# A change to a kernel

A Trainium2 kernel in raw Bass. Each change is traced through the code before it is run; then its result is given, and at the end why.

## The inputs

From the reference program:

~~~python
D_MODEL = 1024
BATCH = 1
SEQ = 256
DEPTH = 2
N_A_LAYERS = DEPTH // 2
N_B_LAYERS = DEPTH - N_A_LAYERS
HEAD_DIM = 64
MIX_WIDTH = D_MODEL
MAIN_WIDTH = 3 * MIX_WIDTH // 4
MEM_WIDTH = MIX_WIDTH // 4
CONV_CH = MAIN_WIDTH
CONV_K = 3
N_FOX_HEADS = MAIN_WIDTH // HEAD_DIM
FOX_WIDTH = N_FOX_HEADS * HEAD_DIM
N_MEM_HEADS = MEM_WIDTH // HEAD_DIM
N_MEM = 256
Q_BLOCK = 128
PEER_HEADS = 8
PEER_NKEYS = 128
PEER_N = PEER_NKEYS * PEER_NKEYS
PEER_DKEY = 256
PEER_HALF = PEER_DKEY // 2
PEER_TOPK = 16
PEER_CHUNK = 128
EPS = 1e-6
kernel_name = "yoco_shortconv_fox_memxattn_peer"
_drawn_inputs = setup_inputs
def setup_inputs(seed: int = 0) -> dict:
    key = jax.random.key(seed)
    ks = jax.random.split(key, 20)
    f32 = jnp.float32
    d = D_MODEL
    def nrm(k, shape, scale):
        return jax.random.normal(k, shape, f32) * scale
    def gain(k, shape):
        return 1.0 + 0.02 * jax.random.normal(k, shape, f32)
    return {
        "x": nrm(ks[0], (BATCH, SEQ, d), 1.0),
        "mem": nrm(ks[1], (BATCH, N_MEM, d), 1.0),
        "g_mix": gain(ks[2], (DEPTH, d)),
        "w_in_a": nrm(ks[3], (N_A_LAYERS, d, 3 * CONV_CH + MEM_WIDTH), d ** -0.5),
        "conv_w": nrm(ks[4], (N_A_LAYERS, CONV_K, CONV_CH), CONV_K ** -0.5),
        "w_in_b": nrm(ks[5], (N_B_LAYERS, d, FOX_WIDTH + MEM_WIDTH), d ** -0.5),
        "w_out": nrm(ks[6], (DEPTH, MIX_WIDTH, d), MIX_WIDTH ** -0.5),
        "g_mem": gain(ks[7], (DEPTH, d)),
        "w_mem_kv": nrm(ks[8], (DEPTH, d, 2 * MEM_WIDTH), d ** -0.5),
        "g_kv": gain(ks[9], (d,)),
        "w_kv": nrm(ks[10], (d, 2 * FOX_WIDTH + N_FOX_HEADS), d ** -0.5),
        "b_f": 2.0 + 0.1 * jax.random.normal(ks[11], (N_FOX_HEADS,), f32),
        "g_ffn": gain(ks[12], (DEPTH, d)),
        "peer_wq": nrm(ks[13], (DEPTH, d, PEER_HEADS * PEER_DKEY), d ** -0.5),
        "peer_keys": nrm(ks[14], (DEPTH, PEER_HEADS, 2, PEER_NKEYS, PEER_HALF), PEER_HALF ** -0.5),
        "peer_u": nrm(ks[15], (DEPTH, PEER_N, d), d ** -0.5),
        "peer_v": nrm(ks[16], (DEPTH, PEER_N, d), PEER_TOPK ** -0.5),
        "g_final": gain(ks[17], (d,)),
    }
def setup_inputs(seed=0):
    import zlib
    import numpy as np
    out = dict(_drawn_inputs(seed))
    spreads = {}
    factors = {'g_mem': 7.726, 'g_kv': 5.378, 'b_f': 4.577, 'g_final': 8.255, 'g_ffn': 3.56}
    for name, (base, spread) in spreads.items():
        noise = np.random.default_rng([zlib.crc32(name.encode()), seed]).standard_normal(out[name].shape)
        drawn = base * np.exp(spread * noise) if base else spread * noise
        out[name] = __import__('jax').numpy.asarray(drawn.astype(out[name].dtype))
    for name, factor in factors.items():
        out[name] = (out[name] * factor).astype(out[name].dtype)
    return out
~~~

## The kernel

This version passes the check below. Parts that the changes do not touch are left out, as marked.

~~~python
from contextlib import ExitStack
import concourse.bass as bass
from concourse import mybir
ALU = mybir.AluOpType
ACT = mybir.ActivationFunctionType
AX = mybir.AxisListType
F32 = mybir.dt.float32
U32 = mybir.dt.uint32
P = 128
D = 1024
KD = D // P
T = 256
NCH = T // P
DH = 64
CONV = 768
NB = CONV // P
NF = CONV // DH
CONV_K = 3
PC = 256
NPAIR = D // P
HEADS = 8
TOPK = 16
NKEY = 128
EPS = 1e-6
SCALE = DH ** -0.5
LOW = -3.0e38
G = 8
GROUPS = HEADS * TOPK // G
PHASES = 4
NT = 4
NT_START = 6
NW = 5
WARM_UP = 15
FOLDED = [7]
SUMMED = [s for s in range(G) if s not in FOLDED]
GP, GD = len(SUMMED), len(FOLDED)
LOOPED = GROUPS * PHASES - 2
BUSY = [*range(0, 4), *range(GROUPS, GROUPS + 10), *range(2 * GROUPS, 2 * GROUPS + 10)]
BUSY_FOLDED = [2, 5, 7]
LATE_FOLDED = {LOOPED: [1, 3, 5, 7], LOOPED + 1: [1, 3, 5, 6, 7]}
def folded(q):
    if not isinstance(q, int):
        return FOLDED
    return BUSY_FOLDED if q in BUSY else LATE_FOLDED.get(q, FOLDED)
def summed(q):
    return [s for s in range(G) if s not in folded(q)]
def counted(q, slots):
    if isinstance(q, int):
        return sum(len(slots(n)) for n in range(q))
    each, base = len(slots(LOOPED - 1)), GROUPS * (PHASES - 1) + 1
    more = counted(base, slots) - each * base
    return each * q + more
def folds_before(q):
    return counted(q, folded)
def sums_before(q):
    return counted(q, summed)
ROUTE_PARTS = 2
def attention_pairs(ph):
    return list(range(NB, NPAIR)) if ph < 2 else list(range(NPAIR))
def make_schedule():
    def attn(ph, *ks):
        return [("attn", ph, k) for k in ks]
    def out(ph, *cols):
        return [("out", ph, i) for i in cols]
    def conv(c, *parts):
        return [("in", c, int(p[1]), p[0]) for p in parts]
    def rms(*step):
        return ("rms", step)
    chunk0 = [*conv(0, "b0"), ("mem_k", 0), *conv(0, "u1"), ("in_q",), ("mem_v", 0), *attn(0, 0), *conv(0, "c1"),
              *attn(0, 1), *conv(0, "b1"), *attn(0, 2), *conv(0, "u2"), *attn(0, 3), *conv(0, "c2"), ("keys", 0),
              *conv(0, "b2"), *out(0, 0, 1, 2, 3)]
    chunk1 = [*conv(1, "b0", "u1", "c1"), *attn(1, 0), *conv(1, "b1"), *attn(1, 1), *conv(1, "u2"), *attn(1, 2, 3)]
    pe_start = [("consts",), rms("xnorm", 0), ("xnorm", 0), *conv(0, "u0"), rms("xnorm", 1), ("xnorm", 1),
                *conv(1, "u0"), rms("mem_rows", 0, 0), ("mem_rows", 0, 0),
                *conv(0, "c0"), rms("mem_rows", 0, 1), ("mem_rows", 0, 1), *chunk0, *conv(1, "c0"),
                rms("ffn", 0), ("ffn", 0), ("route", 0, 0), *chunk1]
    start = [("consts",), rms("xnorm", 0), ("xnorm", 0), rms("xnorm", 1), ("xnorm", 1), rms("mem_rows", 0, 0),
             *conv(0, "u0"), ("mem_rows", 0, 0), rms("mem_rows", 0, 1), *conv(1, "u0"), ("mem_rows", 0, 1),
             *conv(0, "c0"), *chunk0, rms("ffn", 0), ("ffn", 0), *conv(1, "c0"), ("route", 0, 0),
             *chunk1]
    side = {(ph, g): [] for ph in range(PHASES) for g in range(GROUPS)}
    side[0, 0] += [*conv(1, "c2", "b2"), ("route", 0, 1), *out(1, 0, 1)]
    side[0, 1] += [*out(1, 2, 3), rms("ffn", 1)]
    side[0, 2] += [("ffn", 1)]
    side[0, 5] += [("mem_rows", 1, 0)]
    side[0, 7] += [("mem_rows", 1, 1)]
    side[0, 1][0:0] = [("route", 0, 2)]
    for h in range(3, HEADS):
        side[0, 2 * h - 4] += [("route", 0, h)]
    for h in range(HEADS):
        side[0, (3, 5, 7, 9, 11, 12, 13, 14)[h]] += [("route", 1, h)]
    side[0, 4] += [rms("mem_rows", 1, 0)]
    side[0, 6] += [rms("mem_rows", 1, 1)]
    side[0, 12] += [("mem_k", 1)]
    side[0, 13] += [("mem_v", 1)]
    side[0, 14] += [("keys", 1)]
    for ph in (2, 3):
        c = ph - 2
        mix = {g: side[ph - 1, g] for g in range(GROUPS)}
        mix[0] += [rms("norm", c)]
        mix[1] += [("norm", c), ("k", c, 0), ("k", c, 1), ("k", c, 2)]
        mix[2] += [("v", c, 0), ("v", c, 1), ("v", c, 2), ("forget", c)]
        mix[3] += [("qf", c, 0), ("qf", c, 1), ("qf", c, 2), ("qf", c, 3)]
        mix[4] += attn(ph, 0, 1, 2)
        mix[5] += attn(ph, 3, 4)
        mix[6] += attn(ph, 5, 6)
        mix[7] += attn(ph, 7, 8)
        mix[8] += attn(ph, 9) + out(ph, 0, 1, 2, 3) + [rms("ffn", ph)]
        mix[9] += [("ffn", ph)]
    for h in range(7):
        side[1, 9 + h] += [("route", 2, h)]
        side[2, 9 + h] += [("route", 3, h)]
    side[2, 0] += [("route", 2, 7)]
    side[3, 0] += [("route", 3, 7), ("final", 0)]
    def queried(steps):
        return [x for s in steps for x in ([("query", *s[1:]), s] if s[0] == "route" else [s])]
    pe_start, start = queried(pe_start), queried(start)
    side[0, 0][0:0] = [("query", 0, 1)]
    for key in list(side):
        for step in [s for s in side[key] if s[0] == "route" and s != ("route", 0, 1)]:
            at = side[key].index(step)
            ffn = ("ffn", step[1])
            if step[1:] == (1, 0) or ffn not in side[key]:
                side[key].remove(step)
                side[key][0:0] = [step]
                side[group_before(*key)].append(("query", *step[1:]))
            else:
                side[key][at:at] = [("query", *step[1:])]
    return pe_start, start, side
def group_before(ph, g):
    return (ph, g - 1) if g else (ph - 1, GROUPS - 1)
PE_START, START, SIDE = make_schedule()
assert sorted(map(str, PE_START)) == sorted(map(str, START))
def step_tiles(step):
    kind = step[0]
    if kind == "consts":
        return [("gains",)]
    if kind == "xnorm":
        return [("xT", step[1], i) for i in range(2)]
    if kind == "keys":
        return [("key", step[1], i) for i in range(4)]
    if kind == "in":
        return [(step[3], *step[1:3])]
    if kind == "in_q":
        return [("qm",)]
    if kind == "mem_rows":
        return [("mT", *step[1:], i) for i in range(2)]
    if kind in ("mem_k", "mem_v"):
        return [("m" + kind[-1], step[1])]
    if kind == "norm":
        return [("nT", step[1], i) for i in range(2)]
    if kind in ("k", "v", "qf", "out"):
        return [step]
    if kind == "forget":
        return [("f", step[1]), ("cum", step[1])]
    if kind == "attn":
        _, ph, k = step
        n = len(attention_pairs(ph))
        return ([("lg", ph, k)] if k < n else []) + ([("pT", ph, k - 1)] if 1 <= k <= n else []) + \
               ([("y", ph, k - 2)] if k >= 2 else [])
    if kind == "ffn":
        return [("fT", step[1], i) for i in range(2)]
    if kind == "query":
        return [("q", *step[1:])]
    if kind == "route":
        return [("qT", *step[1:]), ("sc", *step[1:])]
    return []
STEPS = PE_START + [s for ph in range(PHASES) for g in range(GROUPS) for s in SIDE[ph, g]]
TILES = [t for s in STEPS for t in step_tiles(s)]
TILE = {t: n for n, t in enumerate(TILES)}
def place_tiles():
    bank, turn, last = {}, {}, [-1] * NT_START
    count = [0] * NT_START
    held = set()
    for n, t in enumerate(TILES):
        if t[0] in ("qT", "sc"):
            b = bank[t] = bank["q", t[1], t[2]]
            turn[t] = turn["q", t[1], t[2]]
            last[b] = n
            if t[0] == "sc":
                held.remove(b)
            continue
        open_banks = [i for i in range(NT_START if n < TILE["fT", 0, 0] else NT) if i not in held]
        b = min(open_banks, key=lambda i: last[i])
        bank[t], turn[t] = b, count[b]
        last[b] = n
        count[b] += 1
        if t[0] == "q":
            held.add(b)
    return bank, turn, count
BANK, TURN, USES = place_tiles()
NOW = [("route", 0, 0), ("route", 0, 1)]
ROUTES = [s[1:] for s in STEPS if s[0] == "route"]
assert ROUTES == [s[1:] for s in STEPS if s[0] == "query"]
LAST_ROUTE = {ph: [r for r in ROUTES if r[0] == ph][-1] for ph in range(PHASES)}
def piece_of(tile):
    kind = tile[0]
    if kind == "mT":
        return "mem", tile[1]
    if kind == "key":
        return "keys", tile[1]
    if kind == "out":
        return (kind, 0, tile[2]) if tile[1] < 2 else tile
    if kind == "q":
        return (kind, 0, tile[2]) if tile[1] < 2 else tile
    if kind in ("u", "c", "b"):
        return kind, tile[2]
    return tile if kind in ("mk", "mv", "qm", "k", "v", "qf") else None
LAST_USE = {}
for _t in TILES:
    if piece_of(_t):
        LAST_USE[piece_of(_t)] = _t
HELD = [("c", 0), ("b", 0), ("u", 1), ("c", 1), ("b", 1), ("u", 2), ("c", 2), ("b", 2)]
GUEST = ("q", 0, 1)
PIECES = [p for p in LAST_USE if p not in HELD and p != GUEST]
PIECE = {t: n for n, t in enumerate(PIECES)}
for _n in range(NW, len(PIECES)):
    assert TILE[LAST_USE[PIECES[_n - NW]]] < min(TILE[t] for t in TILES if piece_of(t) == PIECES[_n])
def trunk(nc, x, mem, g_mix, w_in_a, conv_w, w_in_b, w_out, g_mem, w_mem_kv, g_kv, w_kv, b_f, g_ffn,
          peer_wq, peer_keys, peer_u, peer_v, g_final, out):
    u_rows = peer_u.rearrange("l n d -> (l n) d")
    v_rows = peer_v.rearrange("l n d -> (l n) d")
    NEXP = peer_u.shape[1]
    def weight_source(key):
        kind = key[0]
        if kind == "mem":
            return mem[0].rearrange("(c p) d -> p c d", p=P)
        if kind == "keys":
            return peer_keys[key[1]].rearrange("h t n d -> n (h t) d")
        w, col = {
            "mk": lambda: (w_mem_kv[key[1]], 0),
            "mv": lambda: (w_mem_kv[key[1]], PC),
            "u": lambda: (w_in_a[0], PC * key[1]),
# ... lines 234 to 243 left out
    with ExitStack() as ctx:
        def sb(name, shape, dt=F32):
            return ctx.enter_context(nc.sbuf_tensor(name, shape, dt))
        def sem(name):
            return ctx.enter_context(nc.semaphore(name))
# ... lines 249 to 265 left out
        mvals = sb("mvals", [P, NCH, PC])
        keysT = sb("keysT", [P, 2 * HEADS, NKEY])
        q_rows = sb("q_rows", [P, PC])
        pq = sb("pq", [P, 2, P])
        prob = sb("prob", [P, 2, 2, T])
        probT = sb("probT", [P, 2, 4, P])
        diag = sb("diag", [P, 2 * G, P])
        TAIL = CONV_K - 1
        conv_buf = kv_buf[:, KD * T:]
        conv_in = conv_buf[:, 0:2 * (TAIL + P)].rearrange("p (j t) -> p j t", j=2)
        conv_u = conv_buf[:, 2 * (TAIL + P):2 * (TAIL + P + T)].rearrange("p (j t) -> p j t", j=2)
        conv_tail = conv_buf[:, 2 * (TAIL + P + T):2 * (TAIL + P + T) + NB * TAIL].rearrange("p (j t) -> p j t", j=NB)
        ident = sb("ident", [P, P])
        tri8 = sb("tri8", [P, T])
        causal = sb("causal", [P, P])
        iota16 = sb("iota16", [P, TOPK])
        gainT = sb("gainT", [P, 64])
        w_f = sb("w_f", [P, KD, NF])
        b_f_row = sb("b_f_row", [P, NF])
        logf = sb("logf", [P, NCH, NF])
        csum = sb("csum", [P, NF])
        fz = sb("fz", [P, 6, NF])
        dots = sb("dots", [P, 2 * G])
        gelus = sb("gelus", [P, 2 * G])
        idx_all = sb("idx_all", [P, 2 * HEADS * TOPK], U32)
        gates = sb("gates", [P, 2, HEADS * TOPK])
        stat = sb("stat", [P, 4])
        negmax = sb("negmax", [P, 2, 2])
        psumx = sb("psumx", [P, 2, 2])
        precip = sb("precip", [P, 2, 2])
        topv = sb("topv", [P, 2, TOPK])
        topi = sb("topi", [P, 2, TOPK], U32)
        topf = sb("topf", [P, 2, TOPK])
        rest = sb("rest", [P, 2, NKEY])
        cand = sb("cand", [P, 2, TOPK * TOPK])
        best = sb("best", [P, TOPK])
        bestpos = sb("bestpos", [P, TOPK], U32)
        poshl = sb("poshl", [P, 2, TOPK], U32)
        pick = cand[:, :, :].rearrange("p a n -> p (a n)").rearrange("p (a b) -> p a b", b=TOPK)
        picked = sb("picked", [P, 2, TOPK])
        gexp = sb("gexp", [P, TOPK])
        gstat = sb("gstat", [P, 3])
        GM, GMEM, GKV, CW = 0, 2 * KD, 4 * KD, 5 * KD
        NROW = CW + CONV_K * NB
        acc = ctx.enter_context(nc.psum_tensor("acc", [P, D], F32))
        xf = ctx.enter_context(nc.psum_tensor("xf", [P, D], F32))
        banks = [ctx.enter_context(nc.psum_tensor(f"tile{i}", [P, 512], F32)) for i in range(NT)]
        banks += [xf[:, 512 * i:512 * i + 512] for i in range(NT_START - NT)]
        x_landed = [sem(f"x_landed{i}") for i in range(NCH)]
        rows_landed = sem("rows_landed")
        wf_landed = sem("wf_landed")
        gain_row_landed = sem("gain_row_landed")
        w_landed = [sem(f"w_landed{i}") for i in range(NW)]
        held_landed = [sem(f"held_landed{i}") for i in range(len(HELD))]
        guest_landed = sem("guest_landed")
        u_landed = [sem(f"u_landed{i}") for i in range(G)]
        v_landed = [sem(f"v_landed{i}") for i in range(G)]
        consts_made = sem("consts_made")
        tile_filled = sem("tile_filled")
        tile_emptied = [sem(f"tile_emptied{i}") for i in range(NT_START)]
        xf_made = sem("xf_made")
        q_copied = sem("q_copied")
        pq_made = sem("pq_made")
        head_filled = sem("head_filled")
        v_added = sem("v_added")
        v_folded = sem("v_folded")
        dot_done = sem("dot_done")
        gelu_done = sem("gelu_done")
        diag_made = sem("diag_made")
        acc_read = sem("acc_read")
        dve_done = sem("dve_done")
        xn_made = sem("xn_made")
        ms_made = sem("ms_made")
        rms_made = sem("rms_made")
        xffn_made = sem("xffn_made")
        max_made = sem("max_made")
        exp_made = sem("exp_made")
        prob_made = sem("prob_made")
        best_made = sem("best_made")
        gexp_made = sem("gexp_made")
        idx_made = [sem(f"idx_made{i}") for i in range(2)]
        gate_made = [sem(f"gate_made{i}") for i in range(2)]
        table_loaded = sem("table_loaded")
        fabs_made = sem("fabs_made")
        fexp_made = sem("fexp_made")
        logf_made = sem("logf_made")
        act_done = sem("act_done")
        y_final = sem("y_final")
        out_stored = sem("out_stored")
        def bank(key):
            return banks[BANK[key]]
        def filled(eng, key):
            eng.wait_ge(tile_filled, TILE[key] + 1)
        def emptied(eng, key):
            eng.wait_ge(tile_emptied[BANK[key]], TURN[key] + 1)
        def empties(ins, key):
            ins.then_inc(tile_emptied[BANK[key]], 1)
        def piece(key):
            if key in HELD:
                n = HELD.index(key)
                ring = (u_ring, v_ring)[n // (G // 2)]
                at = 2 * (n % (G // 2))
                return ring[:, at:at + 2, :].rearrange("p a b -> p (a b)")
            if key == GUEST:
                return kv_buf[:, 0:KD * PC]
            return w_ring[:, PIECE[key] % NW, :]
        def piece_landed(eng, key):
            if key in HELD:
                eng.wait_ge(held_landed[HELD.index(key)], 16)
            elif key == GUEST:
                eng.wait_ge(guest_landed, 16)
            else:
                eng.wait_ge(w_landed[PIECE[key] % NW], 16 * (PIECE[key] // NW + 1))
        def heads_ready(ph, h):
            return HEADS * (ph // 2) + (HEADS if ph == 1 else h + 1)
        def rms_calls():
            n = {}
            for s in STEPS + [("final", 1)]:
                if s[0] == "rms":
                    n[s[1]] = len(n)
                elif s[0] == "final":
                    n[s] = len(n)
            return n
        RMS = rms_calls()
        XN = {}
        for s in STEPS:
            if s[0] == "xnorm":
                XN[s] = ("xT", s[1], 1)
            elif s[0] == "mem_rows":
                XN[s] = ("mT", *s[1:], 1)
            elif s[0] == "norm":
                XN[s] = ("nT", s[1], 1)
        XNPOS = {s: n for n, s in enumerate(XN)}
        PAIRS = [(ph, k) for ph in range(PHASES) for k in range(len(attention_pairs(ph)))]
        PAIR = {p: n for n, p in enumerate(PAIRS)}
        block = ctx.enter_context(nc.Block())
        @block.sync
        def _(sp):
            for c in range(NCH):
                sp.dma_start(xres[:, c, :], x[0, P * c:P * c + P, :]).then_inc(x_landed[c], 16)
            for at, src in ((GM, g_mix.rearrange("l (k p) -> (l k) p", p=P)),
                            (GMEM, g_mem.rearrange("l (k p) -> (l k) p", p=P)),
                            (GKV, g_kv.rearrange("(k p) -> k p", p=P)),
                            (CW, conv_w[0].rearrange("t (k p) -> (t k) p", p=P))):
                sp.dma_start(diag[at:at + src.shape[0], 0, :], src).then_inc(rows_landed, 16)
            def load_gain_row(src):
                sp.dma_start(gain_row[:, :], src.partition_broadcast(P)).then_inc(gain_row_landed, 16)
            for key in LAST_USE:
                src = weight_source(key)
                dst = piece(key).rearrange("p (a b) -> p a b", a=src.shape[1])
                if key in HELD:
                    sp.dma_start(dst, src).then_inc(held_landed[HELD.index(key)], 16)
                    continue
                if key == GUEST:
                    filled(sp, ("mv", 0))
                    sp.dma_start(dst, src).then_inc(guest_landed, 16)
                    continue
                n = PIECE[key]
                if n >= NW:
                    filled(sp, LAST_USE[PIECES[n - NW]])
                sp.dma_start(dst, src).then_inc(w_landed[n % NW], 16)
                if key == ("out", 0, 0):
                    load_gain_row(g_ffn[0])
                if key == ("mem", 1):
                    sp.dma_start(w_f[:, :, :], w_kv.rearrange("(k p) n -> p k n", p=P)[:, :, 2 * CONV:])\
                      .then_inc(wf_landed, 16)
                    sp.dma_start(b_f_row[:, :], b_f.partition_broadcast(P)).then_inc(wf_landed, 16)
                if key == ("q", 0, 4):
                    sp.wait_ge(xffn_made, 2)
                    load_gain_row(g_ffn[1])
            sp.wait_ge(xffn_made, PHASES)
            load_gain_row(g_final)
            for c in range(NCH):
                for n, half in enumerate((slice(0, D // 2), slice(D // 2, D))):
                    sp.wait_ge(y_final, 2 * c + n + 1)
                    sp.dma_start(out[0, P * c:P * c + P, half], xn[:, half]).then_inc(out_stored, 16)
            sp.wait_ge(out_stored, 32 * NCH)
        @block.gpsimd
        def _(pool):
            pool.memset(ident[:, :], 0.0).then_inc(consts_made, 1)
            pool.memset(tri8[:, :], -1.0 / SCALE).then_inc(consts_made, 1)
            pool.memset(causal[:, :], 0.0).then_inc(consts_made, 1)
            pool.iota(iota16[:, :], pattern=[[1, TOPK]], base=0, channel_multiplier=0,
                      allow_small_or_imprecise_dtypes=True).then_inc(consts_made, 1)
            pool.wait_ge(consts_made, 4)
            pool.affine_select(out=ident[:, :], in_=ident[:, :], compare_op=ALU.not_equal, fill=1.0, base=0,
                               pattern=[[-1, P]], channel_multiplier=1).then_inc(consts_made, 1)
            pool.affine_select(out=tri8[:, 0:P], in_=tri8[:, 0:P], compare_op=ALU.is_ge, fill=0.0, base=0,
                               pattern=[[1, P]], channel_multiplier=-1).then_inc(consts_made, 1)
            pool.affine_select(out=causal[:, :], in_=causal[:, :], compare_op=ALU.is_ge, fill=LOW, base=0,
                               pattern=[[-1, P]], channel_multiplier=1).then_inc(consts_made, 1)
            def gather(rows_, ring, q, s, landed):
                ph, g = divmod(q, GROUPS)
                col = (ph % 2) * P + G * g + s
                pool.indirect_dma_start(
                    ring[:, s, :], None, rows_[:, :],
                    bass.IndirectOffsetOnAxis(idx_all[:, col:col + 1], 0),
                    element_offset=(ph // 2) * NEXP * D).then_inc(landed[s], 16)
            def gather_u(q, s):
                ph, g = divmod(q, GROUPS)
                if s == 0:
                    pool.wait_ge(idx_made[ph % 2], heads_ready(ph, g // 2))
                if q:
                    pool.wait_ge(dot_done, G * (q - 1) + s + 1)
                else:
                    filled(pool, LAST_USE[HELD[s // 2]])
                gather(u_rows, u_ring, q, s, u_landed)
            def gather_v(q, s):
                if q == 0:
                    filled(pool, LAST_USE[HELD[(G + s) // 2]])
                elif s in folded(q - 1):
                    pool.wait_ge(v_folded, folds_before(q - 1) + folded(q - 1).index(s) + 1)
                else:
                    pool.wait_ge(v_added, sums_before(q - 1) + summed(q - 1).index(s) + 1)
                gather(v_rows, v_ring, q, s, v_landed)
            last = GROUPS * PHASES - 1
            for s in range(G):
                gather_u(0, s)
            for q in range(last):
                if q == last - 1:
                    for s in range(G):
                        gather_u(last, s)
                for s in range(G):
                    gather_v(q, s)
                    if q < last - 1:
                        gather_u(q + 1, s)
            for s in range(G):
                gather_v(last, s)
        @block.scalar
        def _(act):
            def group(q, par, ph, head):
                gate = gates[:, :, :].rearrange("p a n -> p (a n)")
                act.wait_ge(dot_done, G * q + G)
                act.wait_ge(gate_made[ph % 2], heads_ready(ph, head))
                if not (isinstance(q, int) and q < 2):
                    act.wait_ge(v_folded, folds_before(q - 1))
                act.activation(gelus[:, par * G:par * G + G], dots[:, par * G:par * G + G], ACT.Gelu)\
                   .then_inc(gelu_done, 1)
                act.wait_ge(gelu_done, q + 1)
                if not (isinstance(q, int) and q < 2):
                    act.wait_ge(v_added, sums_before(q - 1))
                col = (q % 32) * G if isinstance(q, int) else (q - 32) * G
                for s in range(G):
                    act.activation(gelus[:, par * G + s:par * G + s + 1], gelus[:, par * G + s:par * G + s + 1],
                                   ACT.Copy, scale=gate[:, col + s:col + s + 1]
                                   if isinstance(q, int) else gate[:, bass.ds(col + s, 1)])\
                       .then_inc(act_done, 1)
                act.wait_ge(act_done, G * q + G)
                for s in summed(q):
                    act.activation(diag[:, par * G + s, :], ident[:, :], ACT.Copy,
                                   scale=gelus[:, par * G + s:par * G + s + 1]).then_inc(diag_made, 1)
            def root(step):
                act.wait_ge(ms_made, RMS[step] + 1)
                act.activation(stat[:, 1:2], stat[:, 0:1], ACT.Sqrt).then_inc(rms_made, 1)
            def copy_tile(key, dst, src):
                filled(act, key)
                empties(act.activation(dst, src, ACT.Copy), key)
            def side(step):
                kind = step[0]
                if kind in ("rms", "final"):
                    root(step[1] if kind == "rms" else step)
                elif kind == "keys":
                    if step[1]:
                        filled(act, ("sc", *LAST_ROUTE[1]))
                    for i in range(4):
                        copy_tile(("key", step[1], i), keysT[:, 4 * i:4 * i + 4, :],
                                  bank(("key", step[1], i))[:, :].rearrange("p (a b) -> p a b", a=4))
                elif kind == "in" and step[3] == "u":
                    _, c, j, part = step
                    key = (part, c, j)
                    if j:
                        emptied(act, ("c", c, j - 1))
                    copy_tile(key, conv_u[:, :, P * c:P * c + P],
                              bank(key)[:, 0:2 * P].rearrange("p (a b) -> p a b", a=2))
                elif kind == "in_q":
                    copy_tile(("qm",), qmT, bank(("qm",))[:, :].rearrange("p (a b) -> p a b", a=2))
                elif kind in ("mem_k", "mem_v"):
                    key = step_tiles(step)[0]
                    if step[1]:
                        filled(act, ("y", 1, 1))
                    copy_tile(key, (mkT if kind == "mem_k" else mvals)[:, :, :],
                              bank(key)[:, :].rearrange("p (a b) -> p a b", a=2))
                elif kind == "k":
                    _, c, i = step
                    if c == 0 and i == 0:
                        filled(act, ("mv", 1))
                    copy_tile(step, kT[:, 2 * i:2 * i + 2, P * c:P * c + P],
                              bank(step)[:, 0:2 * P].rearrange("p (a b) -> p a b", a=2))
                elif kind == "v":
                    _, c, i = step
                    copy_tile(step, vals[:, c, PC * i:PC * i + PC], bank(step)[:, 0:PC])
                elif kind == "forget":
                    act.wait_ge(fabs_made, step[1] + 1)
                    act.activation(fz[:, 2, :], fz[:, 1, :], ACT.Exp, scale=-1.0).then_inc(fexp_made, 1)
                elif kind == "qf":
                    _, c, i = step
                    if c == 1:
                        filled(act, ("lg", 2, NPAIR - 1))
                    copy_tile(step, qT[:, 2 * i:2 * i + 2, :],
                              bank(step)[:, 0:2 * P].rearrange("p (a b) -> p a b", a=2))
                elif kind == "attn":
                    _, ph, k = step
                    c, pairs = ph % 2, attention_pairs(ph)
                    if k < len(pairs):
                        n, b = PAIR[ph, k], PAIR[ph, k] % 2
                        fox = pairs[k] < NB
                        width = P * (c + 1) if fox else T
                        act.wait_ge(max_made, n + 1)
                        if not fox and n >= 2:
                            filled(act, ("pT", *PAIRS[n - 2]))
                        lg = bank(("lg", ph, k))[:, :].rearrange("p (a t) -> p a t", a=2)
                        for hh in range(2):
                            src = prob[:, b, hh, 0:width] if fox else lg[:, hh, :]
                            ins = act.activation(prob[:, b, hh, 0:width], src, ACT.Exp,
                                                 bias=negmax[:, b, hh:hh + 1], scale=1.0 if fox else SCALE,
                                                 accum_out=psumx[:, b, hh:hh + 1])
                            if hh == 1 and not fox:
                                empties(ins, ("lg", ph, k))
                            else:
                                ins.then_inc(exp_made, 1)
                        if not fox:
                            emptied(act, ("lg", ph, k))
                            act.sem_inc(exp_made, 1)
                    if 1 <= k <= len(pairs):
                        n = PAIR[ph, k - 1]
                        fox = pairs[k - 1] < NB
                        nblk = 2 * (c + 1) if fox else 4
                        if n >= 2:
                            filled(act, ("y", *PAIRS[n - 2]))
                        copy_tile(("pT", ph, k - 1), probT[:, n % 2, 0:nblk, :],
                                  bank(("pT", ph, k - 1))[:, 0:nblk * P].rearrange("p (a b) -> p a b", a=nblk))
                    if k >= 2:
                        key = ("y", ph, k - 2)
                        if ph >= 2 and k == 2:
                            filled(act, ("out", ph - 2, 3))
                        copy_tile(key, yT[:, pairs[k - 2], P * c:P * c + P], bank(key)[:, 0:P])
                elif kind == "query":
                    _, ph, h = step
# ... lines 604 to 611 left out
            def gate_exp(step):
                _, ph, h = step
                n = ROUTES.index((ph, h))
                act.wait_ge(best_made, n + 1)
                act.activation(gexp[:, :], best[:, :], ACT.Exp, bias=gstat[:, 0:1],
                               accum_out=gstat[:, 1:2]).then_inc(gexp_made, 1)
            def sides(steps):
                for step in steps:
                    side(step)
                for step in steps:
                    if step[0] == "route":
                        gate_exp(step)
# ... lines 624 to 626 left out
            for step in START:
                sides([step])
            for ph in range(PHASES - 1):
                for g in range(GROUPS):
                    group(GROUPS * ph + g, g % 2, ph, g // 2)
                    sides(SIDE[ph, g])
            base = GROUPS * (PHASES - 1)
            for g in range(2):
                group(base + g, g, PHASES - 1, 0)
                sides(SIDE[PHASES - 1, g])
            with act.Fori(1, GROUPS // 2 - 1) as i:
                for par in range(2):
                    group(i * 2 + (base + par), par, PHASES - 1, i)
            for q in (LOOPED, LOOPED + 1):
                group(q, q % 2, PHASES - 1, GROUPS // 2 - 1)
            root(("final", 1))
        @block.tensor
        def _(pe):
            order = iter(TILES)
            def take(key):
                assert next(order) == key, key
                if TURN[key]:
                    pe.wait_ge(tile_emptied[BANK[key]], TURN[key])
                return banks[BANK[key]]
            def same_bank(key):
                assert next(order) == key, key
                return bank(key)
            def done(ins):
                ins.then_inc(tile_filled, 1)
            def project(out_ap, lhs, rhs):
                for k in range(KD):
                    ins = pe.matmul(out_ap, lhs(k), rhs(k), start=(k == 0), stop=(k == KD - 1))
                return ins
            def columns_out(key, src, width):
                t = take(key)[:, 0:2 * width].rearrange("p (a b) -> p a b", a=2)
                w = piece(piece_of(key)).rearrange("p (k n) -> p k n", k=KD)
                piece_landed(pe, piece_of(key))
                for a in range(2):
                    ins = project(t[:, a, :], lambda k: w[:, k, P * a:P * a + P], src)
                done(ins)
            def tokens_out(key, src):
                t = take(key)
                w = piece(piece_of(key)).rearrange("p (k n) -> p k n", k=KD)
                piece_landed(pe, piece_of(key))
                done(project(t[:, 0:PC], src, lambda k: w[:, k, :]))
            def transposes(key, blocks):
                t = take(key)
                for i, b in enumerate(blocks):
                    ins = pe.transpose(t[:, P * i:P * i + P], b, ident[:, :])
                done(ins)
            def group(q, par, first=False):
                for n_, s in enumerate(summed(q)):
                    pe.wait_ge(diag_made, sums_before(q) + n_ + 1)
                    pe.wait_ge(v_landed[s], 16 * q + 16)
                    for n in range(2):
                        ins = pe.matmul(acc[:, 512 * n:512 * n + 512], diag[:, par * G + s, :],
                                        v_ring[:, s, 512 * n:512 * n + 512], start=(first and s == 0), stop=False,
                                        skip_group_check=True)
                    ins.then_inc(v_added, 1)
            def side(step):
# ... lines 687 to 750 left out
                elif kind == "out":
# ... lines 752 to 758 left out
                    tokens_out(step, lambda k: yT[:, k, P * (ph % 2):P * (ph % 2) + P])
                elif kind == "ffn":
                    ph = step[1]
                    pe.wait_ge(xffn_made, ph + 1)
# ... lines 763 to 787 left out
            def attention(ph, k):
# ... lines 789 to 800 left out
                if k < len(pairs):
# ... lines 802 to 805 left out
                    for hh in range(2):
                        r = slice(DH * hh, DH * hh + DH)
                        q = qT[r, j, :] if ph >= 2 else qmT[r, j - NB, P * c:P * c + P]
                        keys = kT[r, j, 0:width] if fox else mkT[r, j - NB, :]
                        ins = pe.matmul(t[:, hh, 0:width], q, keys, start=True, stop=not fox)
                        if fox:
                            h = 2 * j + hh
# ... lines 813 to 842 left out
            for step in PE_START:
                side(step)
            for ph in range(PHASES - 1):
                for g in range(GROUPS):
                    for step in SIDE[ph, g]:
                        side(step)
                    if g == 0 and ph:
                        pe.wait_ge(acc_read, ph)
                    group(GROUPS * ph + g, g % 2, first=(g == 0))
            base = GROUPS * (PHASES - 1)
            for g in range(2):
                for step in SIDE[PHASES - 1, g]:
                    side(step)
                if g == 0:
                    pe.wait_ge(acc_read, PHASES - 1)
                group(base + g, g, first=(g == 0))
            with pe.Fori(1, GROUPS // 2 - 1) as i:
                for par in range(2):
                    group(i * 2 + (base + par), par)
# ... lines 862 to 864 left out
        def _(dve):
            links = [0]
            def link(ins):
                settle(mark(ins))
            def mark(ins):
                ins.then_inc(dve_done, 1)
                links[0] += 1
                return links[0]
            def settle(at):
                dve.wait_ge(dve_done, at)
            def routes_of(steps):
                for step in steps:
                    if step[0] == "route" and step not in NOW:
                        yield from route(*step[1:])
            def group(q, par, ph, between=iter(()), q_first=False):
                if not (isinstance(q, int) and q < 2):
                    dve.wait_ge(gelu_done, q - 1)
                for s in range(G):
                    dve.wait_ge(u_landed[s], 16 * q + 16)
                    dve.tensor_tensor_reduce(u_ring[:, s, :], u_ring[:, s, :], xf[:, :], 1.0, 0.0,
                                             ALU.mult, ALU.add, dots[:, par * G + s:par * G + s + 1])\
                       .then_inc(dot_done, 1)
                    if not (isinstance(q, int) and (q == 0 or q > LOOPED)) and s in folded(q - 1):
                        fold(q - 1, 1 - par, (ph - 1 if q_first else ph) % 2, s)
                    for _ in range(ROUTE_PARTS if s else 0):
                        next(between, None)
                for _ in between:
                    pass
            def place_row(ph):
                if ph:
                    dve.wait_ge(dot_done, G * GROUPS * ph)
                else:
                    for i in range(NT, NT_START):
                        dve.wait_ge(tile_emptied[i], USES[i])
                dve.tensor_copy(xf[:, :], xffn[:, ph % 2, :]).then_inc(xf_made, 1)
                dve.wait_ge(xf_made, ph + 1)
            def fold(q, par, c, s):
                row = xres[:, c, :]
                dve.wait_ge(act_done, G * q + G)
                dve.wait_ge(v_landed[s], 16 * q + 16)
                if not (isinstance(q, int) and q == 0 and s == folded(q)[0]):
                    dve.wait_ge(v_folded, folds_before(q) + folded(q).index(s))
                dve.scalar_tensor_tensor(out=row, in0=v_ring[:, s, :], scalar=gelus[:, par * G + s:par * G + s + 1],
                                         in1=row, op0=ALU.mult, op1=ALU.add).then_inc(v_folded, 1)
            def read_sum(ph):
                q = GROUPS * (ph + 1)
                dve.wait_ge(v_added, sums_before(q))
                row = xres[:, ph % 2, :]
                if ph < PHASES - 1:
                    dve.wait_ge(v_folded, folds_before(q))
                dve.tensor_tensor(row, acc[:, :], row, ALU.add).then_inc(acc_read, 1)
                dve.wait_ge(acc_read, ph + 1)
            def fold_late():
                for q in (LOOPED, LOOPED + 1):
                    for s in folded(q):
                        if (q, s) == (LOOPED + 1, 6):
                            dve.wait_ge(v_folded, folds_before(q) + folded(q).index(s))
                            read_sum(PHASES - 1)
                        fold(q, q % 2, 1, s)
                dve.wait_ge(v_folded, folds_before(LOOPED + 2))
            def inverse_rms(step, src, scratch):
                link(dve.tensor_tensor_reduce(scratch, src, src, 1.0, 0.0, ALU.mult, ALU.add, stat[:, 3:4]))
                dve.tensor_scalar(stat[:, 0:1], stat[:, 3:4], 1.0 / D, EPS, ALU.mult, ALU.add).then_inc(ms_made, 1)
                dve.wait_ge(rms_made, RMS[step] + 1)
                link(dve.reciprocal(stat[:, 2:3], stat[:, 1:2]))
            def normalize(step, src):
                n = XNPOS[step]
                if n:
                    filled(dve, list(XN.values())[n - 1])
                inverse_rms(step, src, xn[:, :])
                dve.tensor_scalar(xn[:, :], src, stat[:, 2:3], None, ALU.mult).then_inc(xn_made, 1)
            def gained(key, dst, col):
                t = bank(key)[:, :].rearrange("p (a b) -> p a b", a=4)
                return dve.tensor_tensor(dst, t, gainT[:, col:col + 4].unsqueeze(2).to_broadcast([P, 4, P]),
                                         ALU.mult)
            def start_norm(step):
# ... lines 941 to 948 left out
                elif kind == "norm":
                    normalize(step, xres[:, step[1], :])
                elif kind == "ffn":
                    ph = step[1]
                    if ph >= 2:
# ... lines 954 to 962 left out
            def side(step):
# ... lines 964 to 1000 left out
                elif kind == "out":
# ... lines 1002 to 1004 left out
                    empties(dve.tensor_tensor(part, part, bank(step)[:, 0:PC], ALU.add), step)
                elif kind == "ffn":
                    ph = step[1]
                    if ph >= 2:
                        filled(dve, ("q", *LAST_ROUTE[ph - 2]))
                    for i in range(2):
                        key = ("fT", ph, i)
                        filled(dve, key)
                        empties(dve.tensor_copy(fT[:, ph % 2, 4 * i:4 * i + 4, :],
                                                bank(key)[:, :].rearrange("p (a b) -> p a b", a=4)), key)
                elif kind == "route" and step in NOW:
                    for _ in route(*step[1:]):
                        pass
# ... lines 1018 to 1105 left out
            def route(ph, h):
# ... lines 1107 to 1171 left out
                if ph >= 2:
                    for s in range(G):
                        dve.wait_ge(v_landed[s], 16 * GROUPS * (ph - 1))
                col = (ph % 2) * P + TOPK * h
                dve.scalar_tensor_tensor(out=idx_all[:, col:col + TOPK], in0=picked[:, 0, :], scalar=float(NKEY),
# ... lines 1177 to 1182 left out
                if ph >= 2:
                    dve.wait_ge(act_done, G * GROUPS * (ph - 1))
                dve.tensor_scalar(gates[:, ph % 2, TOPK * h:TOPK * h + TOPK], gexp[:, :], gstat[:, 2:3], None,
                                  ALU.mult).then_inc(gate_made[ph % 2], 1)
            def finish(c):
                if c:
                    dve.wait_ge(out_stored, 32)
                else:
                    filled(dve, ("nT", 1, 1))
                inverse_rms(("final", c), xres[:, c, :], xn[:, :])
                dve.wait_ge(gain_row_landed, 48)
                for half in (slice(0, D // 2), slice(D // 2, D)):
                    dve.scalar_tensor_tensor(out=xn[:, half], in0=xres[:, c, half], scalar=stat[:, 2:3],
                                             in1=gain_row[:, half], op0=ALU.mult, op1=ALU.mult).then_inc(y_final, 1)
            dve.wait_ge(consts_made, 7)
            for step in START:
                side(step)
            for ph in range(PHASES - 1):
                place_row(ph)
                for g in range(GROUPS):
                    group(GROUPS * ph + g, g % 2, ph, routes_of(SIDE.get(group_before(ph, g), [])), g == 0)
                    if g == 0 and ph:
                        read_sum(ph - 1)
                    for step in SIDE[ph, g]:
                        side(step)
            last = PHASES - 1
            base = GROUPS * last
            place_row(last)
            for g in range(2):
                group(base + g, g, last, routes_of(SIDE[group_before(last, g)]), g == 0)
                if g == 0:
                    read_sum(last - 1)
                for step in SIDE[last, g]:
                    side(step)
            with dve.Fori(1, GROUPS // 2 - 1) as i:
                for par in range(2):
                    group(i * 2 + (base + par), par, last)
            for q in (LOOPED, LOOPED + 1):
                group(q, q % 2, last)
            fold_late()
            finish(1)
_INS = ["x", "mem", "g_mix", "w_in_a", "conv_w", "w_in_b", "w_out", "g_mem", "w_mem_kv", "g_kv", "w_kv", "b_f",
        "g_ffn", "peer_wq", "peer_keys", "peer_u", "peer_v", "g_final"]
def kernel(**inputs):
# ... lines 1227 to 1232 left out
    for name in _INS:
        a = _np.ascontiguousarray(inputs[name])
        arrays[f"in_{name}_dram"] = a
        args.append(nc.dram_tensor(f"in_{name}_dram", a.shape, _mybir.dt.from_np(a.dtype), kind="ExternalInput").ap())
    shape = inputs["x"].shape
    args.append(nc.dram_tensor("out_dram", shape, _mybir.dt.float32, kind="ExternalOutput").ap())
# ... lines 1239 to 1242 left out
~~~

## The check

Each version is built for the chip and then run in the instruction-level simulator with its race detector on. The run must end, and the outputs must be finite and agree with the reference within bounds. A version can fail by a data race, a semaphore race, a deadlock, NaN or inf, wrong values, a read of memory that it has not written, or a refusal by the build. The simulator fills memory that was never written with NaN and refuses most reads of bytes that still belong to an earlier tile.

## Change 1, to the kernel above

~~~diff
--- before.py
+++ after.py
@@ -478,19 +478,22 @@
                 else:
                     pool.wait_ge(v_added, sums_before(q - 1) + summed(q - 1).index(s) + 1)
                 gather(v_rows, v_ring, q, s, v_landed)
-            last = GROUPS * PHASES - 1
-            for s in range(G):
-                gather_u(0, s)
-            for q in range(last):
-                if q == last - 1:
-                    for s in range(G):
-                        gather_u(last, s)
-                for s in range(G):
-                    gather_v(q, s)
-                    if q < last - 1:
-                        gather_u(q + 1, s)
-            for s in range(G):
-                gather_v(last, s)
+            total = G * GROUPS * PHASES
+            lead = G + 2
+            for n in range(G):
+                gather_u(*divmod(n, G))
+            for n in range(2):
+                gather_v(*divmod(n, G))
+            for n in range(G, lead + 2):
+                gather_u(*divmod(n, G))
+            for n in range(2, total - 2 * G):
+                gather_v(*divmod(n, G))
+                if n + lead < total:
+                    gather_u(*divmod(n + lead, G))
+            for n in range(total - 2 * G + lead, total):
+                gather_u(*divmod(n, G))
+            for n in range(total - 2 * G, total):
+                gather_v(*divmod(n, G))
         @block.scalar
         def _(act):
             def group(q, par, ph, head):
~~~

### Trace

1. The diff has one hunk, in the gpsimd block.
 - It removes `last` and the nested `q`, `s` loops around `gather_u` and `gather_v`.
 - It adds `total = G * GROUPS * PHASES` = 8·16·4 = 512 and `lead = G + 2` = 10, with flat indices turned into `(q, s)` by `divmod(n, G)`.
 - Buffers reached: `u_ring`, `v_ring`, `idx_all` (read). Semaphores: `u_landed`, `v_landed` (incremented); `idx_made`, `dot_done`, `v_added`, `v_folded`, `tile_filled` (waited). No shape, PSUM bank or engine operand changes.

2. Coverage. Queries to `gather_u`: 0..7, then `range(G, lead + 2)` = 8..11, then `n + lead` for n = 2..495 gives 12..505, then `range(total - 2 * G + lead, total)` = 506..511. `gather_v`: 0, 1, then 2..495, then 496..511. Each index appears once, in ascending order. The increments on each slot therefore keep the values 16·(q+1) that the waits expect. No row is missed or gathered twice.

3. New order. Formerly u(n+8) followed v(n); now u(n+10) follows v(n). With n = 8q+6, the gather u(q+2, 0) comes after v(q, 6) and before v(q, 7). With n = 8q+7, u(q+2, 1) follows v(q, 7). The waits sit on the Pool stream, so a blocked `gather_u` also holds back every later `gather_v`.

4. Can u(n+10) overwrite a row still being read? `pool.wait_ge(dot_done, G * (q - 1) + s + 1)` asks for the completed dot n+2, the former user of that slot. The dot itself waited for `u_landed[s]` at its full count. So the same slot never has two gathers in flight, which also respects the Trainium skill's DMA page: one semaphore per in-flight slot, waited in multiples of 16. For v, the waits on `v_added` or `v_folded` of q−1 are unchanged. No race opens in either ring.

5. Index lifetime. Route(2, h) rewrites phase 0's columns of `idx_all` after `dve.wait_ge(v_landed[s], 16 * GROUPS * (ph - 1))` = 256 on all eight slots, so all phase 0 v gathers have landed; phase 0's u gathers were consumed by dots earlier on the vector stream. Route(3, h) has the same wait with 512. The longer lead of u never crosses these, since a u gather first waits for `heads_ready`.

6. First trips. v(0,0) and v(0,1) wait for the last use of `("b", 1)`, which PE_START's chunk1 fills. u(1,0) waits `idx_made[0] >= 1` and `dot_done >= 1`; group 0's dots need only u(0, s). u(2,0), n = 16, stands between v(0,6) and v(0,7) and needs `idx_made[0] >= 2`. Route(0,1) belongs to NOW and runs in the vector side list of (0,0), after group 0, which has no fold. The tensor engine runs that side list before its own group 0. Nothing there needs v(0,7). This place moves on.

7. Does the dot wait alone make a cycle? u(n+10) asks for dot n+2 with v up to n issued. Before dot (q', s'), the vector stream does folds of group q'−1 only in slots below s', plus older groups, so v up to n−6 suffices. `dve.wait_ge(gelu_done, q - 1)` reaches ACT group q'−2, whose `v_added` wait reaches back to sums_before(q'−3). `read_sum(ph - 1)` before dot (16ph+1, 0) needs v up to (16ph−1, 7), while v(16ph, 6) is already issued. Tensor side steps follow the previous tensor group, also supplied. No cycle from `dot_done`.

8. Does the `idx_made` wait make one? Phase 0 heads: route(0, h), h ≥ 3, sits in `side[0, 2h-4]` and runs between dots of vector group 2h−3, while u(2h, 0) stands before v(2h−2, 7). That vector group folds group 2h−4, fully issued. Route(0,2) runs in group 2 and is wanted before v(2,7); group 2 folds group 1. Phase 2: route(2,0) runs in group 26, wanted by u(32,0). Later heads and phase 3 have similar slack.

9. Phase 1 is different: `HEADS if ph == 1` makes u(16, 0) wait for `idx_made[1] >= 8`, so head 7 must be done. Route(1,7) is in `side[0, 14]` by the tuple `(3, 5, 7, 9, 11, 12, 13, 14)[h]`. It is not in NOW, so `routes_of(SIDE.get(group_before(ph, g), []))` runs it inside vector group 15.

10. Pool at that point: n = 118 issues v(14, 6), then `gather_u(*divmod(128, G))` = u(16, 0), and only afterwards n = 119 issues v(14, 7). So v(14,7) waits for route(1,7)'s index.

11. Vector group 15: 14 is not in BUSY and not in LATE_FOLDED, so `folded(14)` = [7]. At s = 7 the stream does the dot, then `fold(q - 1, ...)` with `dve.wait_ge(v_landed[s], 16 * q + 16)` = 240 on slot 7. That value comes only from v(14, 7). The two `next(between, None)` calls of s = 7 and the draining `for _ in between` come after the fold. Before it only s = 1..6 have advanced the route: 12 steps.

12. If the route has not reached its `idx_made[1]` increment within 12 steps, the cycle closes: Pool at u(16,0) waits for the vector stream, and the vector stream at fold(14,7) waits for v(14,7) behind it. Formerly u(16,0) followed v(15,0), so v(14,7) was always out first. A lead of 10 rather than 9 is exactly what places the wait before it.

13. How many yields precede the index? The yields of `route` are among the left-out lines, so the count is not shown. What is printed: `idx_all` is written near the end of the route, after top-k of both halves, candidates, best and picks; 14 calls per group are budgeted by `ROUTE_PARTS = 2`, and a draining loop follows for a remainder. A route that finished in few parts would hardly need two parts per dot. The increment is thus more likely after step 12 than before, but this is not proved.

14. Tail. u(506..511) = (63, 2..7) wait for dots of group 62, whose u rows are all issued. Group 62's dots come with folds of group 61; v through 495 = (61, 7) is issued before those u gathers. ACT group 61 needs no v of group 62. v(62) and v(63) follow. This end closes.

15. Weighing: data, counts, ring reuse and tail all hold. The single live fault is the cycle at u(16,0), v(14,7) and fold(14,7), static and independent of DMA timing, conditional only on the unseen number of route parts. The forecast is a deadlock near the end of phase 0; should the route produce its index within twelve parts, the version would pass, the riskiest access u(16,0) then being covered by the `idx_made` wait.

Verdict before the run: it deadlocks (chance of passing: 30 in 100).

### Result

The version deadlocked.

~~~text
DeadlockException: Deadlock detected!
simulate(): machine quiescent with 13 timeline(s) still parked — deadlock:
  Core 0: DVE waits for PL, PL waits for DVE.
  The program has branches, so an instruction said to be still to come may never run.
  Core 0: DVE is stuck at I-10815 (EventSemaphore, just before kernel.py:910): v_landed7 (Sem134) is 224 and must be >= 240. PL I-1235 (DMACopy, kernel.py:460) would add 16, but comes 4 instructions after I-1228, where PL is stuck; 49 more instructions would add to it.
  Core 0: PL is stuck at I-1228 (EventSemaphore, just before kernel.py:460): idx_made1 (Sem164) is 7 and must be >= 8. DVE I-10822 (TensorScalarPtr, kernel.py:1179) would add 1, but comes 4 instructions after I-10815, where DVE is stuck; 8 more instructions would add to it.
  Core 0: ACT is stuck at I-4927 (EventSemaphore, just before kernel.py:505): dot_done (Sem149) is 128 and must be >= 136. DVE I-13320 (ISA, kernel.py:887) would add 1, but comes 10 instructions after I-10815, where DVE is stuck; 303 more instructions would add to it.
  Core 0: SP is stuck at I-121 (DMACopy, kernel.py:426): tile_filled (Sem136) is 116 and must be >= 119. PE I-7593 (Matmult, kernel.py:678) would add 1, but comes 39 instructions after I-7541, where PE is stuck; 135 more instructions would add to it.
  Core 0: PE is stuck at I-7541 (Matmult, kernel.py:685): v_landed0 (Sem127) is 240 and must be >= 256. PL I-1243 (DMACopy, kernel.py:460) would add 16, but comes 8 instructions after I-1228, where PL is st
~~~

## Trying a fix

Steps 9 to 12 found this cycle. DVE I-10815 is fold(14, 7), needing v_landed7 240 against 224; PL I-1228 is u(16, 0), needing idx_made1 8 against 7. I-1235 and I-10822 stand behind them. Only this gather must follow v(14, 7); later heads finish earlier.

~~~diff
--- before.py
+++ after.py
@@ -489,5 +489,7 @@
             for n in range(2, total - 2 * G):
                 gather_v(*divmod(n, G))
-                if n + lead < total:
+                if n + lead == G * GROUPS + 1:
+                    gather_u(GROUPS, 0)
+                if n + lead < total and n + lead != G * GROUPS:
                     gather_u(*divmod(n + lead, G))
             for n in range(total - 2 * G + lead, total):
~~~

At n = 118 no u gather is issued; at n = 119 v(14, 7) goes first, then u(16, 0) and u(16, 1). Fold(14, 7) can pass and route(1, 7) can finish. Every row stays gathered once and in slot order, so all counts hold. Route(1, 7) should not need group 15's v rows. Phases 1 to 3 have not yet run, but their heads are made several groups ahead; a hidden wait in left-out lines remains the risk. Chance of passing: 88 in 100.

The patched version passed the check.

The pass confirms that moving u(16, 0) behind v(14, 7) cures the cycle, and that its guess about route(1, 7) held; on a chip the patched version was not run. It gives up one slot of lead for one gather. "Several groups ahead" is false for phase 1 as the waits stand: route(1, 7) runs in vector group 15, and the wait of u(16, 0) demands it, although group 16 itself reads only head 0's indices. Lowering `HEADS if ph == 1` is another, untested place.

## Why change 1 failed

The rule comes from the code and the message: streams issue in order, and each of the two blocked waits needs an increment that stands behind the other. The ACT, SP and PE waits are consequences. The first kernel had the same `heads_ready` and fold, and its gather order protected it. The semaphore waits are in the program itself, so a chip would hang as well.

The trace in hindsight. Steps 9 to 11 decided it, and they recount correctly. Step 7 is false where it says `gelu_done` reaches "ACT group q'−2, whose `v_added` wait reaches back to sums_before(q'−3)". In that group the `v_added` wait follows the `gelu_done` increment, so of ACT's own `v_added` waits the increment depends only on those of earlier groups, up to sums_before(q'−4). The vector stream does reach the wait for sums_before(q'−3), but through the `act_done` wait of fold (q'−2, 7), which stands before dot (q', 0). Folds of group q'−1 ahead of a later dot reach sums_before(q'−2) in the same way, which step 7 does not list. These sums use v rows only up to group q'−3, already issued, so its conclusion stands. Steps 12 and 13 rested on the left-out yields of `route`. The message settles that doubt: the eighth increment stands 4 instructions after the stuck wait. The patched version keeps the lead of 10 for every other gather in the main loop and ran to the end, which bears out the slack of step 8 and the tail of step 14.

To carry over. When gathers on one in-order queue are issued further ahead, list each semaphore wait that now precedes an older gather, and check that the stream supplying it does not first wait for that older gather, directly or through another stream, especially at a phase boundary where the wait demands all heads.
